# A change to a kernel

A Trainium2 kernel in raw Bass. Each change is traced through the code before it is run; then its result is given, and at the end why.

## The inputs

From the reference program:

~~~python
D_MODEL = 1024
BATCH = 1
SEQ = 256
DEPTH = 1
N_HEADS = 8
QK_NOPE_DIM = 64
QK_ROPE_DIM = 32
V_HEAD_DIM = 64
Q_LORA_RANK = 256
KV_LORA_RANK = 128
ATTN_WIDTH = N_HEADS * V_HEAD_DIM
CONV_WIDTH = 512
CONV_K = 3
N_BRANCH = 2
BRANCH_WIDTH = 512
D_FF = 2816
N_SUB = 3
ROPE_THETA = 10000.0
Q_BLOCK = 128
EPS = 1e-6
IN_COLS = Q_LORA_RANK + KV_LORA_RANK + QK_ROPE_DIM + 3 * CONV_WIDTH + N_BRANCH * D_MODEL
GRID_W = 64
HEAD_DIM_A = 128
N_Q_HEADS_A = 8
N_KV_HEADS_A = 2
HEAD_DIM_B = 64
N_HEADS_PER_DIL = 4
DIL_PAIRS = ((128, 1), (512, 4), (2048, 16))
N_HEADS_B = N_HEADS_PER_DIL * len(DIL_PAIRS)
BAND_BLOCK = 64
N_REL_BUCKETS = 32
REL_MAX_DIST = 1024
D_FF_2 = 4 * D_MODEL
D_PLE = 256
NORM_EPS = 1e-6
NEG_INF = -1e30
SPLIT_SIZES = (
    N_Q_HEADS_A * HEAD_DIM_A,
    N_KV_HEADS_A * HEAD_DIM_A,
    N_KV_HEADS_A * HEAD_DIM_A,
    N_HEADS_B * HEAD_DIM_B,
    N_HEADS_B * HEAD_DIM_B,
    N_HEADS_B * HEAD_DIM_B,
    D_MODEL,
    D_MODEL,
)
def setup_inputs(seed=0):
    out = dict(first_inputs(seed))
    for name, value in second_inputs(seed + 1).items():
        if name != "x":
            out[name + "_2"] = value
    return out
def setup_inputs(seed=0):
    import zlib
    import numpy as np
    out = dict(_drawn_inputs(seed))
    spreads = {}
    factors = {'b_ada': 2.871,
     'q_a_norm': 8.0,
     'kv_a_norm': 8.0,
     'q_norm_nope': 8.0,
     'k_norm_nope': 8.0,
     'q_norm_rope': 8.0,
     'k_norm_rope': 8.0,
     'norm_mix_g_2': 7.644,
     'b_gate_2': 21.684,
     'q_norm_g_2': 8.0,
     'k_norm_g_2': 8.0,
     'norm_ple_g_2': 200.0,
     'norm_mlp_g_2': 5.835,
     'p_2': 3.428,
     'w_ple_gate_2': 4.888,
     'w_ple_2': 3.437}
    for name, (base, spread) in spreads.items():
        noise = np.random.default_rng([zlib.crc32(name.encode()), seed]).standard_normal(out[name].shape)
        drawn = base * np.exp(spread * noise) if base else spread * noise
        out[name] = __import__('jax').numpy.asarray(drawn.astype(out[name].dtype))
    for name, factor in factors.items():
        out[name] = (out[name] * factor).astype(out[name].dtype)
    return out
~~~

## The kernel

This version passes the check below. Parts that the changes do not touch are left out, as marked.

~~~python
from contextlib import ExitStack
import numpy as np
import concourse.bass as bass
from concourse import mybir
from concourse.alu_op_type import AluOpType as ALU
F32, F32R, I32, BF16 = mybir.dt.float32, mybir.dt.float32r, mybir.dt.int32, mybir.dt.bfloat16
FN = mybir.ActivationFunctionType
AXIS = mybir.AxisListType
NR, NS = 4, 4
U = 2048
D, T, NF, NH1 = 1024, 256, 8, 22
EPS = 1e-6
# ... lines 13 to 23 left out
def unit_list():
# ... lines 25 to 30 left out
    def ada(*ids):
        return ("ada", [("ada", i, 0, 1024) for i in ids])
    def ada_pairs(first, n):
        return [ada(first + i, first + i + 1) for i in range(0, n, 2)]
# ... lines 35 to 48 left out
    for k in range(8):
        out.append(ada(8 + k, k))
# ... lines 51 to 84 left out
            ("conv_out", 2), ("gates", 1), ("gates", 2), ("gates", 0), ("gates", 3), ("gates", 4), ("gates", 5),
            ("gates", 6), ("gates", 7)]
ADA_1 = [1, 3, 4, 5, 8, 10, 11, 13, 13, 15, 17, 17, 19, 19, 21, 23]
ADA_2 = [0, 4, 4, 4, 13, 14, 15, 19]
# ... lines 89 to 95 stand in the diff
HEADS_AT, KEYS_AT, ATTENTION_AT = (37, 53), 75, 70
TURN_K, TURN_Q, TURN_B = (20, 10), (13, 7), (3, 10)
COLS = [("b_ada", 72), ("norm_w", 24), ("q_a", 2), ("kv_a", 1), ("wq", 1), ("wk", 1), ("conv", 12), ("b_gate", 16),
        ("mix_g", 8), ("mlp_g", 8), ("ple_g", 8)]
ROWS = [("q_rope", 32), ("k_rope", 32), ("q_g", 128), ("k_g", 128), ("fin_g", 1024)]
CONS = [("ident", 128), ("ones", 128), ("invn", 4), ("invh", 48), ("invf", 16)]
# ... lines 102 to 105 left out
    out, at = {}, 0
# ... lines 107 to 121 left out
class Issued:
    def __init__(self, ins):
        self.ins = ins
    def then_inc(self, signal, n):
        if self.ins is not None:
            self.ins.then_inc(signal.sem, n)
class Engine:
    def __init__(self, e):
        self.e, self.passed = e, {}
    def wait_ge(self, signal, value):
        if self.passed.get(signal.name, 0) < value:
            self.passed[signal.name] = value
            if self.e is not None:
                self.e.wait_ge(signal.sem, value)
    def activation(self, o, i, func=FN.Copy, **kw):
        return Issued(self.e and self.e.activation(o, i, func, **kw))
    def tensor_tensor(self, *a):
        return Issued(self.e and self.e.tensor_tensor(*a))
    def tensor_scalar(self, *a, **kw):
        return Issued(self.e and self.e.tensor_scalar(*a, **kw))
# ... lines 142 to 153 left out
    def matmul(self, o, w, m, start, stop):
        return Issued(self.e and self.e.matmul(o, w, m, start=start, stop=stop, skip_group_check=True))
# ... lines 156 to 161 left out
        self.ap, self.before = ap, before
# ... lines 163 to 172 left out
class Ring:
    def __init__(self, bufs):
        self.bufs, self.i = bufs, 0
    def take(self):
# ... lines 177 to 181 left out
        raise AssertionError("every piece is held")
class Memory:
    def __init__(self, nc, ctx, wts, xt, c_in, pos, cols_in, rows_in, cons_in, cons2_in, relb, pT, scratch, out):
# ... lines 185 to 192 left out
        self.x = sb("x", [128, NF, T])
        self.h = sb("h", [128, 2, NF, T + 2], F32R)
# ... lines 195 to 198 left out
        self.csil = sb("csil", [128, 1024])[:, :]
        self.junk = sb("junk", [128, 1024], BF16)[:, :]
        self.con = sb("con", [128, NCON])
# ... lines 202 to 207 left out
        self.acc = sb("acc", [128, T])[:, :]
        self.rbc = sb("rbc", [128, T])[:, :]
# ... lines 210 to 227 left out
        self.ident, self.ones = self.kc("ident"), self.kc("ones")
# ... lines 229 to 238 left out
    def kc(self, name):
        a, b = OK[name]
        return self.con[:, a:b]
# ... lines 242 to 244 left out
    def reg(self, kb, n, dt=None):
        assert kb * 256 + n <= RK * 256
        key = (kb, n, dt)
        if key not in self.regs:
            name = f"R{kb}_{n}" + ("" if dt is None else "r")
            self.regs[key] = self.nc.alloc_sbuf_tensor_at(name, [128, n], dt or F32, offset=self.R0 + kb * 1024)
        return self.regs[key][:, :]
# ... lines 252 to 257 left out
        return self.h[:, 0, k, 0:T], self.h[:, 1, k, 0:T]
    def hk2(self, k):
        return self.h[:, 0, k, :], self.h[:, 1, k, :]
    def half(self, w, p):
        n = self.widths[self.wunits[w]]
# ... lines 263 to 268 stand in the diff
        return self.reg(36 + 3 * t, 768).rearrange("p (h d) -> p h d", h=8)
    def qrs(self):
        return self.reg(56, 512)
    def v1(self, t):
        return self.reg(24 + 2 * t, 512)
# ... lines 274 to 317 left out
    def up(self, name, *events, by=1):
        s = self.m.sema(name)
        s.n += by
        for ev in events:
            self.m.events[ev] = (name, s.n)
        self.own = s, s.n
        return s, by
    def at(self, *event):
        if event not in self.m.events:
            assert self.e.e is None, event
            return self.m.sema("early"), 0
        name, n = self.m.events[event]
        return self.m.sema(name), n
# ... lines 331 to 336 left out
class Plan:
    def __init__(self, m):
        self.m, self.steps = m, []
        self.loads, self.taken, self.w, self.cur, self.used, self.lead = 0, 0, 0, None, 0, 0
        self.pend, self.split, self.hold = [], set(), False
        self.apart, self.late = False, set()
# ... lines 343 to 350 left out
    def add(self, name, *args):
        self.steps.append((name, args))
# ... lines 353 to 356 left out
    def take_unit(self):
        i = self.taken
        self.taken += 1
        kind, blocks = self.m.units[i]
        if kind == "ada":
            self.pend += [("ada", i, b, n) for b, (_, n, _, _) in enumerate(blocks)]
        else:
            w = self.m.windex[i]
            self.add("hi", i, w, (0,) if self.apart else (0, 1))
            if self.apart:
                self.late.add(w)
            self.pend += [("lo", i, w, p) for p in range(2)]
    def fill(self, n=1):
        for _ in range(0 if self.hold else n):
            self.piece()
    def piece(self):
        if self.pend:
            name, i, *a = self.pend.pop(0)
            if name == "lo" and a[0] in self.late:
                self.late.remove(a[0])
                self.add("hi", i, a[0], (1,))
            self.add(name, i, *a)
            if name == "lo":
                self.split.add(tuple(a))
            if not self.pend or self.pend[0][1] != i:
                self.load()
    def flush(self):
        while self.pend:
            self.piece()
    def need(self, n):
        m = self.m
        if self.cur is None:
            last = m.wunits[min(self.w + self.lead, len(m.wunits) - 1)]
            while self.taken <= last:
                while len(self.pend) > (AHEAD if self.lead else 0):
                    self.piece()
                self.take_unit()
# ... lines 394 to 396 left out
        for part in range(self.used * 2 // width, -(-(self.used + n) * 2 // width)):
            while (self.cur, part) not in self.split:
                self.piece()
    def went(self, n):
# ... lines 401 to 403 left out
        before = self.tiles
        self.tiles += n // 128
        if self.lead and self.tiles // PACE > before // PACE and len(self.pend) > KEEP and not self.hold:
            self.piece()
# ... lines 408 to 426 left out
    def square(self, st, f, permuted=False):
        b = self.m.tq.take() if f else None
        self.add("square", st, f, b, permuted)
        if f == 0:
            return
        if f < NF - 1:
            self.fill()
            self.add("sum_squares", st, f, b)
            done(b, ("acc", st, f))
        else:
            self.last_square = b
    def token_factor(self, st, on_pool=False):
        bank = self.m.banks[7].take()
# ... lines 440 to 444 left out
    def x_norm(self, st, on_pool=False):
        bank = self.token_factor(st, on_pool)
        if st == "f1":
# ... lines 448 to 454 left out
    def norm_rows(self, norm, func=FN.Copy):
        st, bank, diag = norm
# ... lines 457 to 459 left out
        self.add("rbc", st, bank, func)
        done(bank, ("rbc", st))
    def hx(self, st, f, permuted=False):
        self.add("hx_hi", st, f, permuted)
        self.fill()
        self.add("hx_lo", st, f, permuted)
    def glu_evac(self, st, bank, j):
        s, q = self.m.tq.take(), self.m.tq.take()
        self.add("silu", st, j, bank, s)
        self.fill()
# ... lines 470 to 473 left out
        self.fill()
        self.add("hid_lo", st, j, q)
        done(q, ("hid", st, j))
    def glu2(self, st, bk, j, between=None):
# ... lines 478 to 484 left out
    def glu_evac2(self, st, banks, j):
# ... lines 486 to 492 left out
        self.fill()
# ... lines 494 to 497 left out
        self.fill()
# ... lines 499 to 509 left out
    def residual(self, st, f, bank, nst, permuted=False, shift=None):
# ... lines 511 to 514 left out
        self.square(nst, f, permuted)
# ... lines 516 to 519 left out
    def first_ffn(self):
        m = self.m
        B, tq = m.banks, m.tq
        self.add("zeros")
        self.add("load_x")
# ... lines 525 to 530 stand in the diff
            self.add("spread_c", i, cb[i])
# ... lines 532 to 563 stand in the diff
                self.lead = 1
            for j in range(8):
                for i in range(2):
                    self.mm(128, "up", "f1", j, k, i, bk[j])
                if k == 7:
                    if j in TAKE_AFTER:
                        self.take_unit()
                    self.glu_evac("f1", bk[j], j)
        self.lead = NS - 1
        ring = Ring(B[0:7])
        for j in range(8, NH1):
            bank = ring.take()
            for k in range(8):
                for i in range(2):
                    self.mm(128, "up", "f1", j, k, i, bank)
            self.glu_evac("f1", bank, j)
# ... lines 580 to 585 left out
        self.add("exp_ready")
        self.add("gcol", 0, 0.5)
        self.add("acol", 1, range(8))
        for f, bank in self.down("f1", ring, NH1, "down"):
            self.residual("f1", f, bank, "m1", shift=1)
    def mixer_1(self):
# ... lines 592 to 621 left out
        for i in range(3):
# ... lines 623 to 626 left out
            self.add("c_hi", i, cbuf[i // 2])
            if i == 1:
                self.add("c_squares", sqs[0])
            self.fill()
            self.add("c_lo", i, cbuf[i // 2])
        self.add("kr_shifted", cbuf[1], zbs[3])
        done(zbs[3], ("kr_shifted",))
        done(cbuf[0], ("c_lo", 1))
        def c_sums():
# ... lines 636 to 639 left out
            done(cbuf[1], ("c_sums",), ("c_lo", 2))
# ... lines 641 to 647 left out
        def conv_in(i, between):
# ... lines 649 to 658 left out
            self.fill()
            self.add("conv_u", i, xs, zc, y)
            self.add("conv_tap", i, y)
            self.fill()
# ... lines 663 to 666 left out
        def conv_out(i, between):
# ... lines 668 to 670 left out
            for n in range(2):
# ... lines 672 to 677 left out
                self.fill()
# ... lines 679 to 716 left out
        self.fill()
# ... lines 718 to 723 left out
        self.fill()
# ... lines 725 to 797 left out
        self.apart = False
# ... lines 799 to 813 left out
        for f, bank in self.down("m1", bk, 8, "down_1"):
# ... lines 815 to 840 left out
        for f, bank in self.down("f2", bk, NH1, "down"):
# ... lines 842 to 1004 left out
        for f, bank in self.down("m2", bk, 8, "down_2"):
# ... lines 1006 to 1138 left out
class Sync(Program):
    def run(self):
        steps = {"load_c": self.load_c, "load_con": self.load_con, "load": self.load,
# ... lines 1142 to 1144 left out
        for name, args in self.plan.steps:
            if name in steps:
                steps[name](*args)
# ... lines 1148 to 1150 left out
    def load_con(self):
        m, e = self.m, self.e
        e.dma_start(m.con[:, :], m.cons_in[:, :]).then_inc(*self.up("con_in", ("con",), by=16))
        e.dma_start(m.cols[:, :], m.cols_in[:, :]).then_inc(*self.up("cols_in", ("cols",), by=16))
    def load(self, i):
        m, e = self.m, self.e
        if i >= NR:
            kind, blocks = m.units[i - NR]
            if kind == "ada":
                e.wait_ge(*self.at("ada", blocks[-1][1]))
            else:
                e.wait_ge(*self.at("lo", m.windex[i - NR], 1))
# ... lines 1163 to 1170 left out
    def load_mask(self):
        m, e = self.m, self.e
        e.wait_ge(*self.at("x", "f1", 7))
# ... lines 1174 to 1228 left out
class Tensor(Program):
    def run(self):
        steps = {"spread_c": self.spread_c, "keep_busy": self.keep_busy, "token_sums": self.token_sums, "spread": self.spread, "up": self.up_tile,
# ... lines 1232 to 1241 left out
        for name, args in self.plan.steps:
            if name in steps:
                steps[name](*args)
    def weights(self, n):
# ... lines 1246 to 1250 left out
        for part in range(a * 2 // width, -(-(a + n) * 2 // width)):
            e.wait_ge(*self.at("lo", self.cur, part))
        return m.ring[:, s, 0, a:a + n], m.ring[:, s, 1, a:a + n]
    def went(self, ins, n, *events):
# ... lines 1255 to 1258 left out
        if events:
            ins.then_inc(*self.up("products", *events))
# ... lines 1261 to 1268 left out
    def wide_tile(self, o, x, start, stop, *events):
        e = self.e
        w = self.weights(128)
        e.matmul(o.rearrange("p (s n) -> p s n", s=2), w[0], x, start, stop)
# ... lines 1273 to 1282 stand in the diff
        z = m.zeros()
        for _ in range(IDLE[n]):
            e.matmul(m.banks[6].ap[:, 0:128], z, z, True, True)
    def token_sums(self, st, bank, sq):
# ... lines 1287 to 1297 stand in the diff
            e.matmul(b[:, 256 + 2 * i:258 + 2 * i], m.acc[:, 128 * i:128 * (i + 1)], m.ones[:, 0:2], i == 0, False)
        e.wait_ge(*self.at("square", st, 7))
        e.matmul(b[:, 256:258], sq.ap[:, 0:128], m.ones[:, 0:2], False, True)
        e.matmul(b[:, 258:260], sq.ap[:, 128:256], m.ones[:, 0:2], False, True).then_inc(
            *self.up("token_sums", ("sums", st)))
    def spread(self, st, i, bank, g):
        m, e = self.m, self.e
        e.wait_ge(*self.at("diagonal", st, i))
        e.matmul(bank.ap[:, 128 * i:128 * (i + 1)], m.ones, g.ap[:, 0:128], i == 0, True).then_inc(
# ... lines 1307 to 1355 left out
    def project(self, name, k, i, n, banks):
# ... lines 1357 to 1362 left out
        ins = self.product(banks[i].ap[0:n, 0:T + 2], w, self.m.hk2(k), k == 0, k == 7)
        self.went(ins, n, *([("project", name)] if k == 7 and i == len(banks) - 1 else []))
    def c_sums(self, b, sqs, cbuf):
# ... lines 1366 to 1368 left out
        for i in range(2):
            if i == 1:
                e.wait_ge(*self.at("c_square", 2))
            for t in range(2):
                e.matmul(b.ap[:, 4 * i + 2 * t:4 * i + 2 * t + 2], sqs[i].ap[:, 128 * t:128 * t + 128], m.ones[:, 0:2],
# ... lines 1374 to 1378 left out
    def queries(self, k, qn, qr):
# ... lines 1380 to 1382 left out
        e.wait_ge(*self.at("c_lo", k))
        for t in range(2):
# ... lines 1385 to 1388 left out
            ins = self.product(qr.ap[:, 256 * t:256 * t + 256], at, (w[0][:, 512:768], w[1][:, 512:768]),
                               k == 0 and t == 0, k == 1)
        self.went(ins, 768, *([("queries",)] if k == 1 else []))
    def keys(self, kn, v_b):
# ... lines 1393 to 1395 left out
        e.wait_ge(*self.at("c_lo", 2))
        for t in range(2):
# ... lines 1398 to 1400 left out
            ins = self.product(v_b[t].ap, at, (w[0][:, 512:1024], w[1][:, 512:1024]), True, True)
        self.went(ins, 1024, ("keys",))
    def turn_heads(self, src, hp, b):
        m, e = self.m, self.e
        self.turn(b)
        for i in range(2):
            for t in range(2):
# ... lines 1408 to 1414 left out
                ins = e.transpose(b.ap[0:96, c:c + 128], nat[:, 2 * hp + i, :], m.ident)
        ins.then_inc(*self.up("heads_turned", ("turn_heads", src, hp)))
# ... lines 1417 to 1432 left out
    def pv_1(self, hp, o, pts):
# ... lines 1434 to 1437 left out
        for part in range(2):
            for i, pt in enumerate(pts):
# ... lines 1440 to 1442 left out
                else:
                    ins = e.matmul(a[:, 128:256], m.v1(1)[:, 64 * h:64 * h + 64], pt.ap[:, 256:384], False, True)
        ins.then_inc(*self.up("pv1_ready", ("pv_1", hp)))
# ... lines 1446 to 1462 left out
    def natural(self, name, k, n, b):
# ... lines 1464 to 1468 left out
        for i in range(2):
            at = a[0][:, 128 * i:128 * (i + 1)], a[1][:, 128 * i:128 * (i + 1)]
            ins = self.product(b[i].ap[:, 0:n], at, w, k == 0, k == 7)
        self.went(ins, n, *([("natural", name)] if k == 7 else []))
    def turn_2(self, name, b, src):
# ... lines 1474 to 1481 left out
        for i in range(2 if name[0] == "kA" else 4):
            ins = e.transpose(b.ap[:, 128 * i:128 * i + 128], src.ap[:, 128 * i:128 * i + 128], m.ident)
        ins.then_inc(*self.up("qk_turned", ("turn_2", name)))
# ... lines 1485 to 1494 left out
    def turn_pa(self, n, b, p):
# ... lines 1496 to 1498 left out
        for i, c in enumerate((0, 2, 1, 3)):
            ins = e.transpose(b.ap[:, 128 * i:128 * i + 128], p.ap[:, 128 * c:128 * c + 128], m.ident)
        ins.then_inc(*self.up("pA_turned", ("turn_pA", n)))
# ... lines 1502 to 1510 left out
    def scores_b(self, n, *banks):
# ... lines 1512 to 1517 left out
        for g in range(3):
            i = 2 * g + a
            for side, b in enumerate(banks):
# ... lines 1521 to 1523 left out
                ins = e.matmul(o, m.QB()[rows, i, 128 * t:128 * t + 128], k, g == 0, True)
        ins.then_inc(*self.up("scoresB_ready", ("scores_B", n)))
    def turn_pb(self, n, b, p):
# ... lines 1527 to 1529 left out
        for i in range(4):
            ins = e.transpose(b.ap[:, 128 * i:128 * i + 128], p.ap[:, 128 * i:128 * i + 128], m.ident)
        ins.then_inc(*self.up("pB_turned", ("turn_pB", n)))
    def pv_b(self, n, o_bank, pts):
# ... lines 1534 to 1541 left out
        for i in range(4):
            v = m.vB(i if i < 2 else t)
            for side, pt in enumerate(pts):
                s = 2 * a + side + (0 if i < 2 else 4 * (i - 1))
                ins = e.matmul(o_bank.ap[64 * side:64 * side + 64, c:c + 128], v[:, 64 * s:64 * s + 64],
                               pt.ap[:, 128 * i:128 * i + 128], i == 0, i == 3)
        ins.then_inc(*self.up("pvB_ready", ("pv_B", n)))
# ... lines 1549 to 1572 left out
    def embed(self, c, k, banks):
# ... lines 1574 to 1578 left out
        for t in range(2):
            p = [a[:, T * k + 128 * t:T * k + 128 * t + 128] for a in m.p_pair()]
            ins = self.product(banks[t].ap, p, w, k == 0, k == 1)
        self.went(ins, 512, *([("embed", c)] if k == 1 else []))
    def embed_gate(self, k, banks):
# ... lines 1584 to 1588 left out
        for t in range(2):
            h = [a[:, 128 * t:128 * t + 128] for a in m.hk(k)]
            ins = self.product(banks[t].ap, h, w, k == 0, k == 7)
        self.went(ins, 512, *([("ple", 0), ("ple", 1)] if k == 7 else []))
    def last_gate(self, n, k, bank):
# ... lines 1594 to 1598 left out
        for part in range(2):
            e.wait_ge(*self.at("lo", w, part))
# ... lines 1601 to 1603 left out
        ins = self.product(bank.ap[:, a - 512:b - 512], h, ws, k == 0, k == 7)
        if k == 7:
            ins.then_inc(*self.up("products", ("ple", n)))
# ... lines 1607 to 1614 left out
X_OF = {"m1": "f1", "f2": "m1", "m2": "f2", "ml": "m2", "pl": ("ml", 1)}
NORM_BEFORE = {"m1": "f1", "f2": "m1", "m2": "f2", "ml": "m2"}
SUB = {"f1": 0, "m1": 1, "f2": 2}
def gain_of(m, st, f):
    if st in ("m1", "f2"):
        i = 8 * SUB[st] + f
        return m.acol[:, i:i + 1]
    return m.cc({"m2": "mix_g", "ml": "mlp_g", "pl": "ple_g"}[st], f)
def hx_tiles(m, st, f, permuted):
    src, (hi, lo) = m.x[:, f, :], m.hk(f)
    return (perm(src), classes(hi), classes(lo)) if permuted else (src, hi, lo)
# ... lines 1626 to 1632 stand in the diff
                 "conv_shift": self.conv_shift, "conv_tap": self.conv_tap, "conv_xs": self.conv_xs, "conv_gate_shift": self.conv_gate_shift,
                 "conv_hi": self.conv_hi, "gate_shift": self.gate_shift, "gate_tanh": self.gate_tanh,
                 "q_out": self.q_out, "qr_out": self.qr_out, "v_out": self.v_out, "k_out": self.k_out,
                 "head_squares": self.head_squares, "heads_kr": self.heads_kr, "turned_heads": self.turned_heads,
# ... lines 1637 to 1645 left out
        for name, args in self.plan.steps:
            if name in steps:
                steps[name](*args)
    def hi(self, i, w, parts):
# ... lines 1650 to 1653 left out
        for p in parts:
            a, b = m.half(w, p)
            e.activation(m.ring[:, w % NS, 0, a:b], m.raw[:, i % NR, a:b]).then_inc(
                *self.up("weights_hi", ("hi", w, p)))
    def load_x(self):
        m, e = self.m, self.e
        e.dma_start(m.x[:, 0:4, :], m.xt[:, 0:4, :]).then_inc(*self.up("x0_in", ("x_in", 0), by=16))
        e.dma_start(m.x[:, 4:8, :], m.xt[:, 4:8, :]).then_inc(*self.up("x1_in", ("x_in", 1), by=16))
    def silu_c(self):
        m, e = self.m, self.e
# ... lines 1664 to 1669 stand in the diff
        e.activation(m.csil[:, 512 * i:512 * i + 512], bank.ap).then_inc(*self.up("c_silu", ("csil", i)))
# ... lines 1671 to 1677 stand in the diff
        if f:
            self.turn(b)
        else:
            e.wait_ge(*self.at("sums", NORM_BEFORE[st]))
        o, x = b.ap if f else m.acc, m.x[:, f, :]
        if permuted:
            o, x = classes(o), perm(x)
        e.activation(o, x, FN.Square).then_inc(
            *self.up("squares", ("square", st, f), *([] if f else [("acc", st, 0)])))
    def rbc(self, st, bank, func):
        m, e = self.m, self.e
        e.wait_ge(*self.at("spread", st, 1))
        e.activation(m.rbc, bank.ap[:, 0:T], func).then_inc(*self.up("factors_ready", ("rbc", st)))
    def acol_0(self, k):
# ... lines 1692 to 1694 left out
        e.wait_ge(*self.at("ada", 8 + k))
        e.activation(m.acol[:, k:k + 1], m.mod[:, 8 + k:9 + k], FN.Identity, scale=w, bias=w).then_inc(
            *self.up("first_scales", ("acol", 0, k)))
    def h_hi(self, k):
        m, e = self.m, self.e
        e.wait_ge(*self.at("xr", k))
        e.wait_ge(*self.at("ada", k))
        e.activation(m.hk(k)[0], m.reg(44 + k, 256), FN.Identity, bias=m.mod[:, k:k + 1]).then_inc(
            *self.up("h_hi", ("h_hi", k)))
    def hx_hi(self, st, f, permuted):
        m, e = self.m, self.e
        src, hi, _ = hx_tiles(m, st, f, permuted)
        e.wait_ge(*self.at("x", X_OF[st], f))
        if st in ("m1", "f2"):
            e.wait_ge(*self.at("acol", SUB[st]))
        e.activation(hi, src, scale=gain_of(m, st, f)).then_inc(*self.up("h_hi", ("hx_hi", st, f)))
    def shift_hi(self, sub):
        m, e = self.m, self.e
        e.wait_ge(*self.at("ada", 24 * sub + 7))
        shift = m.mod[:, 24 * sub:24 * sub + 8].unsqueeze(2).to_broadcast([128, 8, 2])
        e.activation(m.h[:, 0, :, T:T + 2], shift).then_inc(*self.up("shift_hi", ("shift_hi", sub)))
    def silu(self, st, j, bank, s):
# ... lines 1717 to 1719 left out
        e.activation(s.ap, bank.ap[:, 0:T], FN.Silu).then_inc(*self.up("silu", ("silu", st, j)))
# ... lines 1721 to 1724 left out
    def rope_sin(self, b):
        e = self.e
        e.wait_ge(*self.at("rope_angles"))
        e.activation(b.ap[:, 96:128], b.ap[:, 64:96], FN.Sin).then_inc(*self.up("sines"))
        e.activation(b.ap[:, 128:160], b.ap[:, 64:96], FN.Sin, scale=0.5).then_inc(*self.up("sines", ("rope_sin",)))
# ... lines 1730 to 1735 left out
    def c_square(self, i, q, zb, sq):
        e = self.e
        if i != 1:
            self.turn(sq)
        e.wait_ge(*self.at("c_scaled", i))
        e.activation(sq.ap[:, T * (i % 2):T * (i % 2) + T], q.ap, FN.Square, bias=zb.ap[:, 0:1]).then_inc(
            *self.up("c_squares", ("c_square", i)))
    def c_hi(self, i, c):
        e = self.e
        e.wait_ge(*self.at("c_normed", i))
        e.activation(self.m.pair(16 + 2 * i)[0], c.ap[:, T * (i % 2):T * (i % 2) + T]).then_inc(
            *self.up("c_hi", ("c_hi", i)))
    def c_sums_out(self, b, kn):
# ... lines 1749 to 1753 left out
        for t in range(2):
            e.activation(kn.ap[:, 96 + 32 * t:128 + 32 * t], kn.ap[:, 8 + 32 * t:40 + 32 * t], FN.Square,
# ... lines 1756 to 1762 left out
    def conv_xs(self, i, xs, zx):
        e = self.e
        e.wait_ge(*self.at("conv_shift", i, 0))
        e.activation(xs.ap, xs.ap, FN.Identity, bias=zx.ap[:, 0:1]).then_inc(*self.up("conv_xs", ("conv_xs", i)))
# ... lines 1767 to 1781 left out
    def exp_ready(self):
        m, e = self.m, self.e
        e.wait_ge(*self.at("con"))
        e.activation(m.smx[0:1, 0, 7:8], m.ones[0:1, 0:1], FN.Exp).then_inc(*self.up("scalar_own"))
# ... lines 1786 to 1790 left out
    def gate_tanh(self, f, i, q, zb):
# ... lines 1792 to 1795 left out
        e.activation(m.gates1(f)[:, T * i:T * i + T], q.ap, FN.Tanh, scale=0.5, bias=zb.ap[:, 0:1]).then_inc(
# ... lines 1797 to 1814 left out
    def head_squares(self, n, t, b, on_act):
        e = self.e
        if on_act:
# ... lines 1818 to 1820 left out
            e.activation(by_head(b.ap[:, 0:8 * w]), src, FN.Square).then_inc(
# ... lines 1822 to 1833 left out
    def exp_1(self, h, s, p):
# ... lines 1835 to 1837 left out
        for i, (a, b) in enumerate(((0, 256), (256, 384))):
            e.activation(p.ap[:, a:b], s.ap[:, a:b], FN.Exp, scale=-1.0, bias=m[:, i:i + 1],
# ... lines 1840 to 1859 left out
    def gate_silu(self, st, j, s, zb):
# ... lines 1861 to 1863 left out
        e.activation(s.ap, s.ap, FN.Silu, bias=zb.ap[:, 0:1]).then_inc(*self.up("silu", ("gate_silu", st, j)))
    def ka_square(self, t, b, s):
# ... lines 1866 to 1868 left out
        e.activation(s.ap[:, 0:256], b.ap[:, 0:256], FN.Square).then_inc(*self.up("head_squares", ("kA_square", t)))
# ... lines 1870 to 1873 left out
    def qa_square(self, g, t, b, s):
# ... lines 1875 to 1877 left out
        e.activation(s.ap, b.ap, FN.Square).then_inc(*self.up("head_squares", ("qA_square", g, t)))
# ... lines 1879 to 1893 left out
    def exp_a(self, h, s, p):
# ... lines 1895 to 1897 left out
        for t in range(2):
            e.activation(p.ap[:, 256 * t:256 * t + 256], s.ap[:, 256 * t:256 * t + 256], FN.Exp, scale=-1.0,
# ... lines 1900 to 1914 left out
        at = 0
# ... lines 1916 to 1926 left out
    def exp_b(self, n, s, p):
# ... lines 1928 to 1930 left out
        e.activation(p.ap, s.ap, FN.Exp, scale=-1.0, bias=m[:, 2:3], accum_out=m[:, 4:5]).then_inc(
# ... lines 1932 to 1943 left out
    def gate2_tanh(self, f, q):
# ... lines 1945 to 1947 left out
        e.activation(q.ap, q.ap, FN.Tanh, scale=0.5, bias=m.bhalf[:, f:f + 1]).then_inc(
# ... lines 1949 to 1974 left out
    def x_square(self, t, h, b):
# ... lines 1976 to 1979 left out
        e.activation(m.junk[:, 512 * t:512 * t + 512], b.ap, FN.Square, accum_out=m.fst[:, t, h:h + 1]).then_inc(
            *self.up("squares", ("x_square", t, h)))
# ... lines 1982 to 1984 left out
    def ple_tanh(self, n, bank, q):
# ... lines 1986 to 1990 left out
        e.activation(q.ap[:, 0:b - a], bank.ap[:, a % 512:a % 512 + b - a], FN.Tanh, scale=m.fst[:, t, 6:7]).then_inc(
            *self.up("gate_tanh", ("ple_tanh", n)))
    def final_square(self, n):
# ... lines 1994 to 2001 left out
        e.activation(m.junk[:, j:j + b - a], m.xn(t)[:, a:b], FN.Square, accum_out=m.fst[:, t, c:c + 1]).then_inc(
            *self.up("squares", ("final_square", n)))
# ... lines 2004 to 2020 left out
class Elementwise(Program):
# ... lines 2022 to 2043 left out
    def diagonal_of(self, st, i, g, s):
        m, e = self.m, self.e
        self.turn(g)
        e.wait_ge(*self.at("con"))
        e.wait_ge(*self.at("factor", st))
        e.tensor_scalar(g.ap[:, 0:128], m.ident, m.nst[:, 1, i:i + 1], 1.0 / s, ALU.mult, ALU.mult).then_inc(
            *self.up("diagonal_" + self.steps_done, ("diagonal", st, i)))
# ... lines 2051 to 2057 stand in the diff
                 "shift_lo": self.shift_lo, "c_scaled": self.c_scaled, "c_normed": self.c_normed,
                 "c_squares": self.c_squares, "c_lo": self.c_lo, "kr_shifted": self.kr_shifted, "conv_x": self.conv_x,
                 "conv_c": self.conv_c, "conv_u": self.conv_u, "conv": self.conv, "conv_gate": self.conv_gate, "conv_gated": self.conv_gated, "conv_lo": self.conv_lo,
                 "gate_in": self.gate_in, "head_squares": self.head_squares, "head_sums": self.head_sums,
# ... lines 2062 to 2077 left out
        for name, args in self.plan.steps:
            if name in steps:
                steps[name](*args)
    def ada(self, i, b, n):
        m, e = self.m, self.e
        e.wait_ge(*self.at("unit", i))
        e.wait_ge(*self.at("csil", 0))
        e.wait_ge(*self.at("csil", 1))
# ... lines 2086 to 2088 left out
        e.tensor_tensor_reduce(m.junk, m.raw[:, i % NR, 1024 * b:1024 * (b + 1)], m.csil, 1.0, m.cc("b_ada", n),
                               ALU.mult, ALU.add, m.mod[:, n:n + 1]).then_inc(*self.up("modulation", ("ada", n)))
        self.junk_done = self.last()
    def lo(self, i, w, p):
        m, e = self.m, self.e
        a, b = m.half(w, p)
# ... lines 2095 to 2106 stand in the diff
        e.wait_ge(*self.at("square", st, f))
        e.wait_ge(*self.at("acc", st, f - 1))
        e.tensor_tensor(m.acc, m.acc, b.ap, ALU.add).then_inc(*self.up("squares_summed", ("acc", st, f)))
    def token_factor(self, st, bank, on_pool):
# ... lines 2111 to 2137 left out
    def acol(self, sub, fs):
# ... lines 2139 to 2142 left out
        e.wait_ge(*self.at("ada", c + n - 1))
        e.scalar_tensor_tensor(m.acol[:, i:i + n], m.mod[:, c:c + n], 1.0, m.cc("norm_w", i, n), ALU.add,
                               ALU.mult).then_inc(*self.up("scales", ("acol", sub)))
    def xr(self, k):
        m, e = self.m, self.e
        e.wait_ge(*self.at("x_in", k // 4))
        e.wait_ge(*self.at("rbc", "f1"))
        e.wait_ge(*self.at("acol", 0, k))
        e.scalar_tensor_tensor(m.reg(44 + k, 256), m.x[:, k, :], m.acol[:, k:k + 1], m.rbc, ALU.mult,
                               ALU.mult).then_inc(*self.up("xr", ("xr", k)))
    def h_lo(self, k):
        m, e = self.m, self.e
        hi, lo = m.hk(k)
        e.wait_ge(*self.at("h_hi", k))
        e.scalar_tensor_tensor(lo, m.reg(44 + k, 256), m.mod[:, k:k + 1], hi.bitcast(F32), ALU.add,
                               ALU.subtract).then_inc(*self.up("h_lo", ("h", "f1", k)))
# ... lines 2159 to 2163 left out
    def hid_lo(self, st, j, q):
        e = self.e
        hi, lo = self.m.pair(2 * j)
        e.wait_ge(*self.at("hid_hi", st, j))
        e.tensor_tensor(lo, q.ap, hi.bitcast(F32), ALU.subtract).then_inc(*self.up("hidden_lo", ("hid", st, j)))
    def rope_angles(self, b):
# ... lines 2170 to 2173 left out
        e.wait_ge(*self.at("con"))
# ... lines 2175 to 2214 left out
    def gcol(self, sub, factor):
        m, e = self.m, self.e
        a = 24 * sub + 16
        e.wait_ge(*self.at("ada", a + 7))
# ... lines 2219 to 2230 left out
    def hx_lo(self, st, f, permuted):
        m, e = self.m, self.e
        src, hi, lo = hx_tiles(m, st, f, permuted)
        e.wait_ge(*self.at("hx_hi", st, f))
        e.scalar_tensor_tensor(lo, src, gain_of(m, st, f), hi.bitcast(F32), ALU.mult, ALU.subtract).then_inc(
            *self.up("h_lo", ("h", st, f)))
    def shift_lo(self, sub):
# ... lines 2238 to 2240 left out
        e.tensor_tensor(m.h[:, 1, :, T:T + 2], shift, m.h[:, 0, :, T:T + 2].bitcast(F32), ALU.subtract).then_inc(
            *self.up("shift_lo", ("shift", sub)))
    def c_scaled(self, i, bank, q):
# ... lines 2244 to 2246 left out
        e.wait_ge(*self.at("rbc", "m1"))
        e.wait_ge(*self.at("c_shift", i))
        e.tensor_tensor(o, bank.ap[0:n, 0:T], m.rbc[0:n, :], ALU.mult).then_inc(*self.up("c_scaled", ("c_scaled", i)))
# ... lines 2250 to 2257 left out
    def c_squares(self, sq):
        e = self.e
        e.wait_ge(*self.at("c_square", 1))
        e.tensor_tensor(sq.ap[:, 0:T], sq.ap[:, 0:T], sq.ap[:, T:2 * T], ALU.add).then_inc(
            *self.up("c_squares_summed", ("c_squares",)))
    def c_lo(self, i, c):
        e = self.e
        hi, lo = self.m.pair(16 + 2 * i)
        e.wait_ge(*self.at("c_hi", i))
        e.tensor_tensor(lo, c.ap[:, T * (i % 2):T * (i % 2) + T], hi.bitcast(F32), ALU.subtract).then_inc(
            *self.up("c_lo", ("c_lo", i)))
# ... lines 2269 to 2273 left out
    def conv_x(self, i, bank, xs):
# ... lines 2275 to 2277 left out
        e.tensor_tensor(xs.ap, bank.ap[:, 0:T], m.rbc, ALU.mult).then_inc(*self.up("conv_x", ("conv_x", i)))
    def conv_c(self, i, bank, y):
        m, e = self.m, self.e
        self.turn(y)
        e.tensor_tensor(y.ap[:, T:2 * T], bank.ap[:, 0:T], m.rbc, ALU.mult).then_inc(*self.up("conv_c", ("conv_c", i)))
# ... lines 2283 to 2299 left out
    def conv_gate(self, i, n, bank, y):
# ... lines 2301 to 2303 left out
        e.tensor_tensor(y.ap[:, T:2 * T], bank.ap[:, 0:T], m.rbc, ALU.mult).then_inc(
# ... lines 2305 to 2311 left out
    def conv_lo(self, n, y):
        e = self.e
        hi, lo = self.m.pair(2 * n)
        e.wait_ge(*self.at("conv_hi", n))
        e.tensor_tensor(lo, y.ap[:, 0:T], hi.bitcast(F32), ALU.subtract).then_inc(*self.up("conv_lo", ("conv_lo", n)))
    def gate_in(self, f, i, bank, q):
# ... lines 2318 to 2320 left out
        e.tensor_tensor(q.ap, bank.ap[:, 0:T], m.rbc, ALU.mult).then_inc(*self.up("gate_in", ("gate_in", f, i)))
# ... lines 2322 to 2389 left out
    def o_lo_1(self, hp, bank):
        e = self.e
        hi, lo = self.m.pair(28 + 2 * hp)
        e.wait_ge(*self.at("o_hi_1", hp))
        e.tensor_tensor(lo, bank.ap[:, 0:T], hi.bitcast(F32), ALU.subtract).then_inc(*self.up("o_lo", ("o_1", hp)))
# ... lines 2395 to 2406 left out
    def merged_lo(self, f, q):
        e = self.e
        hi, lo = self.m.pair(8 + 2 * f)
        e.wait_ge(*self.at("merged_hi", f))
        e.tensor_tensor(lo, q.ap, hi.bitcast(F32), ALU.subtract).then_inc(*self.up("hidden_lo", ("merged_lo", f)))
    def gate_scaled(self, st, j, bank, s):
        m, e = self.m, self.e
        self.turn(s)
        e.wait_ge(*self.at("rbc", st))
        e.wait_ge(*self.at("shifts", st, j, 1))
        e.tensor_tensor(s.ap, bank.ap[:, 0:T], m.rbc, ALU.mult).then_inc(
            *self.up("gate_scaled", ("gate_scaled", st, j)))
    def up_scaled(self, st, j, bank, q):
        m, e = self.m, self.e
        self.turn(q)
        e.tensor_tensor(q.ap, bank.ap[:, 0:T], m.rbc, ALU.mult).then_inc(*self.up("up_scaled", ("up_scaled", st, j)))
# ... lines 2423 to 2531 left out
    def o_lo_a(self, h, o):
        e = self.e
        hi, lo = self.m.pair(2 * h)
        e.wait_ge(*self.at("o_hi_A", h))
        e.tensor_tensor(lo, o.ap[:, 0:256], hi.bitcast(F32), ALU.subtract).then_inc(*self.up("o_lo", ("o_A", h)))
# ... lines 2537 to 2562 left out
    def o_lo_b(self, t, o):
# ... lines 2564 to 2566 left out
        e.tensor_tensor(m.OB(1)[:, :, c], o.ap.rearrange("p (a n) -> p a n", a=2)[:, :, c],
                        m.OB(0)[:, :, c].bitcast(F32), ALU.subtract).then_inc(*self.up("o_lo", ("o_B", t)))
    def gate2_in(self, f, bank, q):
        m, e = self.m, self.e
        self.turn(q)
        e.wait_ge(*self.at("rbc", "m2"))
        e.wait_ge(*(self.at("gate_a", f) if f < 8 else self.at("gate_b", f - 8)))
        e.tensor_tensor(q.ap, bank.ap[:, 0:T], m.rbc, ALU.mult).then_inc(*self.up("gate_in", ("gate2_in", f)))
# ... lines 2575 to 2590 left out
    def sum_lo_2(self, f, p):
        e = self.e
        hi, lo = self.m.pair(2 * f)
        e.wait_ge(*self.at("sum_hi_2", f))
        e.tensor_tensor(lo, p.ap, hi.bitcast(F32), ALU.subtract).then_inc(*self.up("hidden_lo", ("sum_lo_2", f)))
# ... lines 2596 to 2613 left out
    def hid2_lo(self, half, f, q):
# ... lines 2615 to 2617 left out
        e.tensor_tensor(dst[:, :, 1, :], q.ap.rearrange("p (t n) -> p t n", t=2), dst[:, :, 0, :].bitcast(F32),
                        ALU.subtract).then_inc(*self.up("hidden_lo", ("hid2", half, f)))
    def p_lo(self):
        m, e = self.m, self.e
        hi, lo = m.p_pair()
        e.wait_ge(*self.at("p_hi"))
        e.tensor_tensor(lo, m.reg(32, 512), hi.bitcast(F32), ALU.subtract).then_inc(*self.up("p_lo", ("p_lo",)))
    def down_scaled(self, half, f, bank, q):
        m, e = self.m, self.e
        self.turn(q)
        e.wait_ge(*self.at("rbc", "ml"))
# ... lines 2629 to 2635 left out
        e.tensor_tensor(q.ap, src, m.rbc, ALU.mult).then_inc(
# ... lines 2637 to 2713 left out
class Gpsimd(Elementwise):
    steps_done = "pool_own"
    def run(self):
        steps = {"zeros": self.zeros, "token_factor": self.token_factor, "diagonal": self.diagonal,
# ... lines 2718 to 2721 left out
    def zeros(self):
        self.e.memset(self.m.zeros(), 0.0).then_inc(*self.up("zeros", ("zeros",)))
# ... lines 2724 to 2822 left out
def host_layout(v):
# ... lines 2824 to 2838 left out
    at = 0
# ... lines 2840 to 2849 left out
    ones = np.ones(64, f)
# ... lines 2851 to 2879 left out
~~~

## The check

Each version is built for the chip and then run in the instruction-level simulator with its race detector on. The run must end, and the outputs must be finite and agree with the reference within bounds. A version can fail by a data race, a semaphore race, a deadlock, NaN or inf, wrong values, a read of memory that it has not written, or a refusal by the build. The simulator fills memory that was never written with NaN and refuses most reads of bytes that still belong to an earlier tile. The race detector takes semaphore waits and drains, with what follows from them, as order. Queue order serves between TensorE's matmuls and transposes, except in the row-tile case below; on another engine it does not order a compute instruction's write after an earlier compute instruction's read, whatever the distance. It also counts as data races, when nothing orders them, two engines on one PSUM bank and 32-partition quadrant, reads included; two matmuls from different row tiles of one tiling mode into one bank and quadrant; and two Pool instructions in which different Q7 cores both read or both write the same 16 partitions, the cores being counted from each operand's start partition. A wait on an engine's compute instruction covers its earlier compute instructions. Most reads of SBUF or PSUM bytes last written under another tensor's name are refused, padding included.

## Change 1, to the kernel above

~~~diff
--- before.py
+++ after.py
@@ -89,7 +89,7 @@
 ADA_3 = [5, 6, 9, 17]
 PACE, AHEAD, KEEP = 4, 3, 2
 TAKE_AFTER = (1, 2, 3)
-IDLE = (8, 6, 10)
+IDLE = (10, 5, 10)
 SUMS_AT = (1, 3)
 PLE_PARTS = [(0, 0, 512, 2), (1, 0, 512, 2), (0, 512, 1024, 3), (1, 512, 768, 3), (1, 768, 1024, None)]
 STEP_1, STEP_A, STEP_B = 7, 11, 10.5
@@ -263,6 +263,10 @@
         return n * p // 2, n * (p + 1) // 2
     def zeros(self):
         return self.reg(0, 128)
+    def one_row(self):
+        return self.reg(2, 128, F32R)[0:1, :]
+    def c_parts(self):
+        return self.reg(44, 1024, F32R)[0:1, :], self.reg(48, 1024, F32R)[0:1, :]
     def qnat(self, t):
         return self.reg(28 + 3 * t, 768).rearrange("p (h d) -> p h d", h=8)
     def knat(self, t):
@@ -525,6 +529,7 @@
         self.add("load_c")
         self.add("load_con")
         self.add("silu_c")
+        self.add("c_parts")
         self.add("keep_busy", 0)
         cb = [B[i].take() for i in range(2)]
         for i in range(2):
@@ -532,32 +537,34 @@
         for _ in range(NR):
             self.load()
         self.add("load_rows")
-        for f in range(NF):
+        for f in range(0, NF, 2):
             self.add("square_0", f)
             if f:
                 self.add("sum_squares_0", f)
         for i in range(2):
             self.add("csil", i, cb[i])
             done(cb[i], ("csil", i))
+        self.take_unit()
+        self.piece()
+        self.add("acol_0", 0)
         self.last_square = None
         norm = self.x_norm("f1")
-        self.take_unit()
         self.flush()
+        self.apart = True
         self.take_unit()
         self.norm_rows(norm)
+        self.apart = False
         self.add("keep_busy", 2)
         bk = [b.take() for b in B]
         for k in range(8):
             if k:
                 self.take_unit()
                 self.flush()
+                self.add("acol_0", k)
                 self.take_unit()
-            self.add("acol_0", k)
             self.add("xr", k)
             self.fill()
             self.add("h_hi", k)
-            if k:
-                self.fill()
             self.add("h_lo", k)
             self.flush()
             if k == 7:
@@ -1273,10 +1280,12 @@
         self.went(e.matmul(o[:, 0:T], w[1], x[:, 0, :], False, stop), 128, *events)
     def spread_c(self, i, bank):
         m, e = self.m, self.e
-        e.wait_ge(*self.at("silu_c"))
-        e.wait_ge(*self.at("con"))
-        c = m.reg(52, 1024)[0:1, 512 * i:512 * i + 512]
-        e.matmul(bank.ap, m.ones[0:1, :], c, True, True).then_inc(*self.up("c_spread", ("spread_c", i)))
+        e.wait_ge(*self.at("one_row"))
+        e.wait_ge(*self.at("c_hi"))
+        hi, lo = (a[:, 512 * i:512 * i + 512] for a in m.c_parts())
+        e.matmul(bank.ap, m.one_row(), hi, True, False)
+        e.wait_ge(*self.at("c_lo"))
+        e.matmul(bank.ap, m.one_row(), lo, False, True).then_inc(*self.up("c_spread", ("spread_c", i)))
     def keep_busy(self, n):
         m, e = self.m, self.e
         e.wait_ge(*self.at("zeros"))
@@ -1287,11 +1296,14 @@
         m, e = self.m, self.e
         self.turn(bank)
         b = bank.ap
-        e.wait_ge(*self.at("acc", st, NF - 2 if sq else NF - 1))
+        e.wait_ge(*self.at("acc", st, NF - 2))
         if not sq:
+            e.wait_ge(*self.at("con"))
+            both = m.reg(36, 512)
             for i in range(2):
-                ins = e.matmul(b[:, 256 + 2 * i:258 + 2 * i], m.acc[:, 128 * i:128 * (i + 1)], m.ones[:, 0:2], i == 0,
-                               True)
+                for h in range(2):
+                    ins = e.matmul(b[:, 256 + 2 * i:258 + 2 * i], both[:, 256 * h + 128 * i:256 * h + 128 * (i + 1)],
+                                   m.ones[:, 0:2], i + h == 0, h == 1)
             ins.then_inc(*self.up("token_sums", ("sums", st)))
             return
         for i in range(2):
@@ -1626,7 +1638,7 @@
 B_PARTS = {"kB0": [("k", 0, 4)], "kqB": [("k", 4, 2), ("q", 4, 2)], "qB0": [("q", 0, 4)]}
 class Scalar(Program):
     def run(self):
-        steps = {"exp_ready": self.exp_ready, "hi": self.hi, "load_x": self.load_x, "silu_c": self.silu_c, "csil": self.csil, "square_0": self.square_0, "rbc": self.rbc, "acol_0": self.acol_0, "h_hi": self.h_hi,
+        steps = {"exp_ready": self.exp_ready, "hi": self.hi, "load_x": self.load_x, "silu_c": self.silu_c, "c_parts": self.c_parts, "csil": self.csil, "square_0": self.square_0, "rbc": self.rbc, "acol_0": self.acol_0, "h_hi": self.h_hi,
                  "silu": self.silu, "hid_hi": self.hid_hi, "rope_sin": self.rope_sin, "hx_hi": self.hx_hi,
                  "square": self.square, "shift_hi": self.shift_hi, "c_shift": self.c_shift,
                  "c_square": self.c_square, "c_hi": self.c_hi, "c_sums_out": self.c_sums_out,
@@ -1664,6 +1676,10 @@
         c = m.reg(52, 1024)[0:1, :]
         e.wait_ge(*self.at("c"))
         e.activation(c, c, FN.Silu).then_inc(*self.up("c_silu", ("silu_c",)))
+    def c_parts(self):
+        m, e = self.m, self.e
+        e.wait_ge(*self.at("silu_c"))
+        e.activation(m.c_parts()[0], m.reg(52, 1024)[0:1, :]).then_inc(*self.up("c_silu", ("c_hi",)))
     def csil(self, i, bank):
         m, e = self.m, self.e
         e.wait_ge(*self.at("spread_c", i))
@@ -1671,7 +1687,8 @@
     def square_0(self, f):
         m, e = self.m, self.e
         e.wait_ge(*self.at("x_in", f // 4))
-        e.activation(m.reg(36 + f, 256), m.x[:, f, :], FN.Square).then_inc(*self.up("squares", ("square", "f1", f)))
+        e.activation(m.reg(36 + f, 512).rearrange("p (f t) -> p f t", f=2), m.x[:, f:f + 2, :], FN.Square).then_inc(
+            *self.up("squares", ("square", "f1", f)))
     def square(self, st, f, b, permuted):
         m, e = self.m, self.e
         e.wait_ge(*self.at("x", X_OF[st], f))
@@ -2051,7 +2068,7 @@
 class Vector(Elementwise):
     steps_done = "vector_own"
     def run(self):
-        steps = {"ada": self.ada, "lo": self.lo, "sum_squares_0": self.sum_squares_0, "sum_squares": self.sum_squares,
+        steps = {"ada": self.ada, "lo": self.lo, "c_parts": self.c_parts, "sum_squares_0": self.sum_squares_0, "sum_squares": self.sum_squares,
                  "token_factor": self.token_factor, "diagonal": self.diagonal, "acol": self.acol, "xr": self.xr,
                  "h_lo": self.h_lo, "glu": self.glu, "hid_lo": self.hid_lo, "rope_angles": self.rope_angles,
                  "rope_table": self.rope_table, "gcol": self.gcol, "residual": self.residual, "hx_lo": self.hx_lo,
@@ -2095,12 +2112,23 @@
         e.wait_ge(*self.at("hi", w, p))
         e.tensor_tensor(m.ring[:, w % NS, 1, a:b], m.raw[:, i % NR, a:b], m.ring[:, w % NS, 0, a:b].bitcast(F32),
                         ALU.subtract).then_inc(*self.up("weights_lo", ("lo", w, p)))
+    def c_parts(self):
+        m, e = self.m, self.e
+        hi, lo = m.c_parts()
+        e.wait_ge(*self.at("zeros"))
+        e.tensor_scalar(m.one_row(), m.zeros()[0:1, :], 1.0, None, ALU.add).then_inc(
+            *self.up("c_rest", ("one_row",)))
+        e.wait_ge(*self.at("c_hi"))
+        e.tensor_tensor(lo, m.reg(52, 1024)[0:1, :], hi.bitcast(F32), ALU.subtract).then_inc(
+            *self.up("c_rest", ("c_lo",)))
     def sum_squares_0(self, f):
         m, e = self.m, self.e
+        both = m.reg(36, 512)
+        e.wait_ge(*self.at("square", "f1", 0))
         e.wait_ge(*self.at("square", "f1", f))
-        if f > 1:
-            e.wait_ge(*self.at("acc", "f1", f - 1))
-        e.tensor_tensor(m.acc, m.acc if f > 1 else m.reg(36, 256), m.reg(36 + f, 256), ALU.add).then_inc(
+        if f > 2:
+            e.wait_ge(*self.at("acc", "f1", f - 2))
+        e.tensor_tensor(both, both, m.reg(36 + f, 512), ALU.add).then_inc(
             *self.up("squares_summed", ("acc", "f1", f)))
     def sum_squares(self, st, f, b):
         m, e = self.m, self.e
~~~

### Trace

1. Hunks in the diff's order.
 - `IDLE`: counts of dummy matmuls into bank 6.
 - `one_row` (kb 2, F32R) and `c_parts` (kb 44–47 and 48–51, F32R) are new names.
 - The plan adds step `c_parts`, steps squares by two, and moves `acol_0`, `take_unit`, `piece`, `fill` and `apart`.
 - `spread_c`: two F32R matmuls per bank. The `con` wait goes; `one_row`, `c_hi`, `c_lo` come.
 - `token_sums`: reads `reg(36, 512)` in four matmuls, with a `con` wait.
 - Scalar `c_parts`: increments `c_silu`. `square_0`: 512 wide.
 - Vector `c_parts`: semaphore `c_rest`. `sum_squares_0`: in place in R36_512.

2. `IDLE = (10, 5, 10)` only changes loop counts in `keep_busy`. Each matmul is start/stop into bank 6 on TensorE, behind the `zeros` wait. No consumer counts them.

3. Memory. `reg` places at kb·1024 bytes, and 256 fp32 fill 1 KiB. `zeros` is kb 0–0.5, `one_row` kb 2–2.5, squares kb 36–43, hi 44–47, lo 48–51, c 52–55. These are disjoint. Names are R2_128r, R44_1024r, R48_1024r, R36_512, R38_512, R40_512 and R42_512. Nothing extends past kb 56, which `reg(52, 1024)` already reached.

4. Who writes each new name before its first read? R2_128r: Vector `tensor_scalar(m.one_row(), m.zeros()[0:1, :], 1.0, None, ALU.add)` after the `zeros` wait, giving 1.0. R44_1024r: Scalar `activation(m.c_parts()[0], ...)` after `silu_c`. R48_1024r: Vector subtract after `c_hi`, which on Scalar also covers the silu of R52_1024. TensorE waits on `one_row` and `c_hi` before the first matmul and on `c_lo` before the second. All names match between writer and reader.

5. Semaphores. `c_silu` counts silu_c=1, c_hi=2, csil 0=3, csil 1=4, all from Scalar. c_hi waits on 1, and each csil waits on a `spread_c` that waited on c_hi. `c_rest` counts one_row=1, c_lo=2, both from Vector's FIFO queue. Can `("c_lo",)` collide with `("c_lo", i)`? The keys are different tuples, so no.

6. PSUM in `spread_c`. i=0: bank 0, hi with start True, lo with start False, both over [128, 512]. The first clears the bits, writes and sets them, so the second adds. The result is 1·hi + 1·lo = c on every partition. i=1 does the same in bank 1. Both operands are F32R with K=1 at partition 0, so no row tiles mix. csil waits on the second matmul's increment only, which covers the first.

7. What went with the removed `con` wait? TensorE's readers of `m.ones` are now `token_sums` and `spread`. For f1 the new line `e.wait_ge(*self.at("con"))` precedes the first such matmul, and later ones follow it in the queue. `diagonal_of` waits on `con` itself. `ada` and `acol_0` read `cols`, whose event is separate, so the old `con` wait never ordered them. Their own `cols` waits fall in lines left out.

8. `square_0`, f = 0, 2, 4, 6: x_in indices 0, 0, 1, 1. The output is [128, 2, 256] into R36, R38, R40, R42, with an input of the same shape. Pairs stay inside one DMA half. Each instruction covers both features.

9. `sum_squares_0`. f=2 waits for square 0 and 2, then R36 += R38. f=4 waits on `acc` 2, then adds R40. f=6 waits on `acc` 4 and adds R42. The read-after-write that the Trainium skill's VectorE page warns about is therefore closed by semaphores. Event `("acc", "f1", 6)` exists and equals `NF - 2`, so the merged wait in `token_sums` resolves. The `sq` path keeps its former value, NF − 2.

10. `token_sums`, not sq. (i,h) = (0,0): columns 256:258, start. (0,1): same columns, start False, adds. (1,0): columns 258:260, start False. Does that accumulate stale data? The first start cleared the whole bank across all four quadrants, and only columns 256:258 were set since; the skill's PSUM page says a clear bit overwrites. (1,1) then adds. The slices are 0:128, 256:384, 128:256 and 384:512, so the even and odd halves of each token block are summed once. `last_square = None` is set just before f1's norm; later norms set a tile at f=7.

11. Does `m.acc` lose a value? It was f1's sum and is now untouched there. Square m1 f=0 writes it after `sums` of f1, then `sum_squares` reads it.

12. Reuse of kb 44–51: `xr` writes `reg(44 + k, 256)` on Vector. TensorE reads the same bytes in `spread_c`. `xr` waits on `rbc` f1, `rbc` on `spread` 1, and that matmul sits behind `spread_c` on TensorE; a wait on it covers earlier ones. Vector's own c_lo accesses precede `spread_c` by its `c_lo` wait, so the chain covers them too. `h_hi` and `h_lo` read under `xr`'s name. kb 2 and kb 36–43 return as hidden pairs, written after products far downstream of the same chain.

13. Plan order. Unit 0, if ada(8, 0) as the loop in `unit_list` suggests, leaves pend [(8), (0)]. `piece` emits block n=8 without loading, as pend[0] is still unit 0. `acol_0` 0 then waits on ada 8. Vector: c_parts, sums 2/4/6, ada 8 (waits csil 0, 1). Scalar: silu_c, c_hi, squares, csil 0, 1, acol_0. TensorE: keep_busy, spread_c 0, 1, then token sums. Each wait points to an earlier plan step, or, for Vector's `c_parts`, to Scalar's half of the same step, which waits only on `silu_c`, so no cycle arises. `flush` emits ada 0 and the load.

14. `apart` round. `take_unit` adds `hi` part 0, puts w into `late`, and queues lo 0 and 1. The first `piece` adds `hi` part 1 before lo 0, so `lo` p=1 finds its event; if `norm_rows` fills, the same order holds. `load` waits on `lo` p=1, and each `lo` waits on its `hi`, so the raw slot is free. For k=1 and k=7, `flush` empties ada 8+k and k before `acol_0` k, then weights are taken; the final `flush` still emits the second lo, replacing the dropped `fill`.

15. Operands: no compute engine leaves partition 0 starts, GpSimd gains nothing, PSUM gains only TensorE writes. The `None` second scalar is a plain single-op form.

16. Weighing: no fault is found. The riskiest new access is the `xr` overwrite of the F32R c parts in kb 44–51, closed by `e.wait_ge(*self.at("rbc", "f1"))` through `spread`. The second risk, the unset bits at columns 258:260, is closed by the single start. Unseen lines of `x_norm`, `hi` and `acol_0` leave a small remainder. The forecast is that the version passes.

Verdict before the run: it passes the check (chance of passing: 87 in 100).

### Result

The version passed the check. It also gave the right result on a Trainium2 chip.

## Why change 1 passed

A near version failed with a data race:

~~~text
RaceCondition: Single-core race (core 0)
READ(R2_128r_64) without proper synchronization with prior op WRITE(R2_128r_64) which is DVE instruction #1, but this READ is only synchronized with DVE instructions through #0.
Prior Instruction I-10016 : DVE TensorScalarPtr wait:S[zeros]>=1 out=[dt.float32r@R2_128r_64_set:[[128, 1], [1, 128]]] in=[dt.float32@R0_128_61_set:[[128, 1], [1, 128]], 1] op0=AluOpType.add reverse0=False op1=AluOpType.bypass reverse1=False apply_transpose=False is_tensor_scalar_addr=False is_scalar_tensor_tensor=False is_tensor_tensor_scan=False negate_second_output=False  update:S[c_rest]++1
[cut]
~~~

From that version to this one:

~~~diff
--- before.py
+++ after.py
@@ -1281,4 +1281,5 @@
     def spread_c(self, i, bank):
         m, e = self.m, self.e
+        e.wait_ge(*self.at("one_row"))
         e.wait_ge(*self.at("c_hi"))
         hi, lo = (a[:, 512 * i:512 * i + 512] for a in m.c_parts())
@@ -2116,5 +2117,6 @@
         hi, lo = m.c_parts()
         e.wait_ge(*self.at("zeros"))
-        e.tensor_scalar(m.one_row(), m.zeros()[0:1, :], 1.0, None, ALU.add).then_inc(*self.up("c_rest"))
+        e.tensor_scalar(m.one_row(), m.zeros()[0:1, :], 1.0, None, ALU.add).then_inc(
+            *self.up("c_rest", ("one_row",)))
         e.wait_ge(*self.at("c_hi"))
         e.tensor_tensor(lo, m.reg(52, 1024)[0:1, :], hi.bitcast(F32), ALU.subtract).then_inc(
~~~

The easiest break is `spread_c`, whose first matmul, `e.matmul(bank.ap, m.one_row(), hi, True, False)`, has operands from two engines. Scalar writes `hi`, covered by the wait on `c_hi`. Vector writes `one_row` (R2_128r), and the `c_hi` wait says nothing about that write: Scalar's `c_parts` waits on `silu_c`, not on Vector's `one_row`. The line that orders it is `e.wait_ge(*self.at("one_row"))`, backed by `*self.up("c_rest", ("one_row",))`, which gives the event value 1 of `c_rest`; `c_lo` is value 2.

The near version has neither: its increment names no event and `spread_c` begins with the `c_hi` wait. Its message reports a READ of R2_128r_64 not synchronized with DVE instruction #1, I-10016, the `tensor_scalar` that writes `one_row`. The printed part of the message does not name the reader; it is likely the first matmul of bank 0, because the second follows the `c_lo` wait, which covers the earlier Vector write. The deciding rule, from the check's description, is that semaphore waits give order between engines.

The other risk is the reuse of kb 44–51 by `xr`. It is closed by `e.wait_ge(*self.at("rbc", "f1"))`: `rbc` waits on `spread` 1, which follows `spread_c` on TensorE.

The trace in hindsight. Step 4 decided it: it asks who writes R2_128r and finds the `one_row` wait ahead of the first matmul, the very order the near version lacked. Step 16 did not rank that access, naming the `xr` overwrite instead; its closing chain is sound.

Step 1 is false in "moves `acol_0`, `take_unit`, `piece`, `fill` and `apart`": the diff adds `self.piece()` and both `self.apart` lines and deletes one `self.fill()`. Step 7 is false in "TensorE's readers of `m.ones` are now `token_sums` and `spread`": the tensor step `c_sums` reads `m.ones[:, 0:2]` too, but it belongs to `mixer_1` and so follows the same `con` wait in the queue.

Step 13 rested on unprinted lines of `unit_list` for unit 0, step 7 on unprinted `cols` waits, and step 12's reuse as hidden pairs on unprinted `pair`. The pass removes these doubts for the simulator; the separate chip run gave the right result.

To carry over. When a matmul's constant operand is newly built on another engine, check that the first matmul reading it waits on that writer's own event, or that waits and drains, with what follows from them, order it after that write; a wait on the other operand's producer does not cover it by itself, but does if that producer's engine had waited for the write, directly or through other engines, or if the producer is a later compute instruction on the writer's own engine.
